# A change to a kernel

A Trainium2 kernel in Tile for eight cores. Each change is traced through the code before it is run; then its result is given, and at the end why.

## The inputs

From the reference program:

~~~python
D_MODEL = 1024
BATCH = 1
SEQ = 512
DEPTH = 1
PLE_DIM = 256
CONV_WIDTH = 1024
CONV_K = 3
N_HEADS = 4
QK_DIM = 1024
V_DIM = 2048
DK = QK_DIM // N_HEADS
DV = V_DIM // N_HEADS
CHUNK = 64
EPS = 1e-6
SPLIT_SIZES = (CONV_WIDTH, CONV_WIDTH, CONV_WIDTH, CONV_WIDTH,
               QK_DIM, QK_DIM, V_DIM, V_DIM, V_DIM, N_HEADS, N_HEADS,
               D_MODEL, D_MODEL)
N_IN = sum(SPLIT_SIZES)
SPLIT_POINTS = tuple(int(s) for s in np.cumsum(SPLIT_SIZES)[:-1])
kernel_name = "hybrid_shortconv_mlstm_gated_merge"
_drawn_inputs = setup_float32
def setup_float32(seed: int = 0) -> dict:
    key = jax.random.key(0)
    ks = jax.random.split(key, 16)
    nrm = jax.random.normal
    f32 = jnp.float32
    x = nrm(ks[0], (BATCH, SEQ, D_MODEL), f32)
    p = nrm(ks[1], (DEPTH, BATCH, SEQ, PLE_DIM), f32)
    g_mix = 1.0 + 0.02 * nrm(ks[2], (DEPTH, D_MODEL), f32)
    w_in = nrm(ks[3], (DEPTH, D_MODEL, N_IN), f32) * D_MODEL ** -0.5
    conv_w = nrm(ks[4], (DEPTH, CONV_K, CONV_WIDTH), f32) * CONV_K ** -0.5
    conv_b = 0.02 * nrm(ks[5], (DEPTH, CONV_WIDTH), f32)
    w_a_out = nrm(ks[6], (DEPTH, CONV_WIDTH, D_MODEL), f32) * CONV_WIDTH ** -0.5
    gb_noise = 0.1 * nrm(ks[7], (DEPTH, 2 * N_HEADS), f32)
    f_offset = jnp.concatenate([jnp.zeros((N_HEADS,), f32), jnp.linspace(3.0, 6.0, N_HEADS, dtype=f32)])
    b_gates = gb_noise + f_offset
    g_head = 1.0 + 0.02 * nrm(ks[8], (DEPTH, V_DIM), f32)
    w_b_out = nrm(ks[9], (DEPTH, V_DIM, D_MODEL), f32) * V_DIM ** -0.5
    w_o = nrm(ks[10], (DEPTH, D_MODEL, D_MODEL), f32) * D_MODEL ** -0.5
    g_ple = 1.0 + 0.02 * nrm(ks[11], (DEPTH, D_MODEL), f32)
    w_ple_gate = nrm(ks[12], (DEPTH, D_MODEL, D_MODEL), f32) * D_MODEL ** -0.5
    w_ple = nrm(ks[13], (DEPTH, PLE_DIM, D_MODEL), f32) * PLE_DIM ** -0.5
    g_final = 1.0 + 0.02 * nrm(ks[14], (D_MODEL,), f32)
    return {"x": x, "p": p, "g_mix": g_mix, "w_in": w_in, "conv_w": conv_w,
            "conv_b": conv_b, "w_a_out": w_a_out, "b_gates": b_gates,
            "g_head": g_head, "w_b_out": w_b_out, "w_o": w_o, "g_ple": g_ple,
            "w_ple_gate": w_ple_gate, "w_ple": w_ple, "g_final": g_final}
def setup_float32(seed=0):
    import zlib
    import numpy as np
    out = dict(_drawn_inputs(seed))
    spreads = {}
    factors = {'g_mix': 4.185,
     'conv_b': 44.696,
     'g_head': 64.0,
     'g_ple': 64.0,
     'g_final': 8.251,
     'p': 8.0,
     'w_ple_gate': 8.0,
     'w_ple': 8.0}
    for name, (base, spread) in spreads.items():
        noise = np.random.default_rng([zlib.crc32(name.encode()), seed]).standard_normal(out[name].shape)
        drawn = base * np.exp(spread * noise) if base else spread * noise
        out[name] = __import__('jax').numpy.asarray(drawn.astype(out[name].dtype))
    for name, factor in factors.items():
        out[name] = (out[name] * factor).astype(out[name].dtype)
    return out
def setup_inputs():
    return {k: jnp.asarray(v).astype(jnp.bfloat16) for k, v in setup_float32(0).items()}
~~~

## The kernel

This version passes the check below.

~~~python
import math
from contextlib import ExitStack
import concourse.bass as bass
from concourse import mybir
F32 = mybir.dt.float32
F16 = mybir.dt.float16
BF16 = mybir.dt.bfloat16
ACT = mybir.ActivationFunctionType
OP = mybir.AluOpType
AX = mybir.AxisListType
ALL = ("core_a", "core_b", "hbm")
S, D, KB, TB, TL = 512, 1024, 8, 4, 64
EPS = 1e-6
NF = 14
NWARM = 11
OFF = dict(xa=0, ba=1024, ca=2048, za=3072, q=4096, k=5120, v=6144, o=8192, zb=10240,
           gates=12288, ga=12296, gb=13320)
def input_shard_spec():
    return {
        "p": (None, None, ALL, None),
        "conv_w": (None, None, ALL),
        "conv_b": (None, ALL),
        "g_head": (None, ALL),
    }
def kernel(tc, ins, outs):
    nc = tc.nc
    pe, dve, act, pool, sp = nc.tensor, nc.vector, nc.scalar, nc.gpsimd, nc.sync
    ET = mybir.EngineType
    pid = nc.partition_id()
    hd = (pid >> 1).with_bounds(min_val=0, max_val=3)
    par = (pid & 1).with_bounds(min_val=0, max_val=1)
    out = outs[0]
    win = ins["w_in"][0].rearrange("(k p) n -> p k n", p=128)
    ALLC = [list(range(8))]
    def after(later, earlier):
        tc.add_manual_dep(later.ins, earlier.ins.name,
                          mybir.DependencyInfo(mybir.DependencyClass.Sync, mybir.DependencyReason.DATA),
                          reason="load order")
    with ExitStack() as st:
        cp = st.enter_context(tc.sbuf_pool(name="const", bufs=1))
        wp = st.enter_context(tc.sbuf_pool(name="wts", bufs=1))
        bp = st.enter_context(tc.sbuf_pool(name="big", bufs=1))
        kp = st.enter_context(tc.sbuf_pool(name="work", bufs=2))
        pp = st.enter_context(tc.psum_pool(name="psum", bufs=8))
        st.enter_context(tc.manual_schedule(engines={ET.PE, ET.SP, ET.DVE, ET.Activation}))
        w1 = ExitStack()
        w1p = w1.enter_context(tc.sbuf_pool(name="w1", bufs=1))
        def psum(shape=(128, 512), dt=F32):
            return pp.tile(list(shape), dt, name="ps", tag="ps")
        def ft(nm, shape=(128, S)):
            return kp.tile(list(shape), F32, name=nm, tag="f", bufs=NF)
        u_snd = bp.tile([128, 8, 2, TL], BF16, name="u_snd")
        u_rcv = bp.tile([128, 8, 2, TL], BF16, name="u_rcv")
        ya_snd = bp.tile([128, 8, TL], BF16, name="ya_snd")
        ya_rcv = bp.tile([128, 8, TL], BF16, name="ya_rcv")
        sg_snd = bp.tile([128, 8, 2, TL], BF16, name="sg_snd")
        sg_rcv = bp.tile([128, 8, 2, TL], BF16, name="sg_rcv")
        st_snd = bp.tile([128, TB], F32, name="st_snd")
        st_rcv = bp.tile([128, 8, TB], F32, name="st_rcv")
        o_snd = bp.tile([TL, D], BF16, name="o_snd")
        cst = ExitStack()
        cc = cst.enter_context(tc.collective(replica_groups=ALLC, sems=4,
                                            shared_outs=[u_rcv[:], ya_rcv[:], sg_rcv[:], st_rcv[:]]))
        xt = w1p.tile([128, TB, D], BF16, name="xt")
        for tb in range(TB):
            (sp if tb % 2 == 0 else act).dma_start(
                out=xt[:, tb, :], in_=ins["x"][0, tb * 128:(tb + 1) * 128, :])
        gmx = cp.tile([8, 128], BF16, name="gmx")
        act.dma_start(out=gmx[:], in_=ins["g_mix"][0].rearrange("(a b) -> a b", b=128))
        loads = []
        def chain(ins_, depth):
            if len(loads) >= depth:
                after(ins_, loads[-depth])
            loads.append(ins_)
        wv = w1p.tile([128, KB, 264], BF16, name="wv")
        sp.dma_start(out=wv[:, :, 0:256], in_=win[:, :, bass.ds(OFF["v"] + pid * 256, 256)])
        sp.dma_start(out=wv[:, :, 256:264], in_=win[:, :, OFF["gates"]:OFF["gates"] + 8])
        bgb = cp.tile([128, 8], BF16, name="bgb")
        sp.dma_start(out=bgb[:], in_=ins["b_gates"][0:1, :].to_broadcast([128, 8]))
        def load_w(nm, off, n):
            w = w1p.tile([128, KB, n], BF16, name="w_" + nm)
            chain(sp.dma_start(out=w[:], in_=win[:, :, bass.ds(off, n)]), 4)
            return w
        wk = load_w("k", OFF["k"] + hd * 256, 256)
        wq = load_w("q", OFF["q"] + hd * 256, 256)
        wo_ = load_w("o", OFF["o"] + pid * 256, 256)
        wzb = load_w("zb", OFF["zb"] + pid * 256, 256)
        vecs = cp.tile([128, 128], BF16, name="vecs")
        dve.memset(vecs[:], 0.0)
        sp.dma_start(out=vecs[0:8, :], in_=ins["g_ple"][0].rearrange("(a b) -> a b", b=128))
        sp.dma_start(out=vecs[8:11, :], in_=ins["conv_w"][0])
        sp.dma_start(out=vecs[11:12, :], in_=ins["conv_b"][:, :])
        sp.dma_start(out=vecs[12:14, :], in_=ins["g_head"][0].rearrange("(a b) -> a b", b=128))
        sp.dma_start(out=vecs[14:22, :], in_=ins["g_final"][:].rearrange("(a b) -> a b", b=128))
        GPLE, CW, CB, GH, GF = 0, 8, 11, 12, 14
        wcv = {n: load_w(n, OFF[n] + pid * 128, 128) for n in ("xa", "ca", "ba", "za")}
        wgg = load_w("gg", OFF["ga"] + par * 1024 + hd * 256, 256)
        pown = cp.tile([TL, 256], BF16, name="pown")
        sp.dma_start(out=pown[:], in_=ins["p"][0, 0])
        xown = bp.tile([128, D], BF16, name="xown")
        pool.memset(xown[TL:, :], 0.0)
        sp.dma_start(out=xown[0:TL, :], in_=ins["x"][0, bass.ds(pid * TL, TL), :])
        wple = wp.tile([128, 2, D], BF16, name="wple")
        chain(sp.dma_start(out=wple[:], in_=ins["w_ple"][0].rearrange("(k p) n -> p k n", p=128)), 3)
        def load_full(nm, src, kb):
            w = wp.tile([128, kb, D], BF16, name="f_" + nm)
            v = src.rearrange("(k p) n -> p k n", p=128)
            for i in range(kb):
                chain(sp.dma_start(out=w[:, i, :], in_=v[:, i, :]), 4)
            return w
        wb = load_full("wb", ins["w_b_out"][0], 16)
        wa = load_full("wa", ins["w_a_out"][0], 8)
        wo = load_full("wo", ins["w_o"][0], 8)
        wg = load_full("wg", ins["w_ple_gate"][0], 8)
        act.preload_act_table_set("natural_log_exp_and_others")
        warm = cp.tile([128, 512], BF16, name="warm")
        dve.memset(warm[:], 0.0)
        nhalf = cp.tile([128, 4], F32, name="nhalf")
        dve.memset(nhalf[:], -0.5)
        def ident(dt, nm):
            t = cp.tile([128, 128], dt, name=nm)
            dve.memset(t[:], 0.0)
            pool.affine_select(out=t[:], in_=t[:], compare_op=OP.not_equal, fill=1.0, base=0,
                               pattern=[[-1, 128]], channel_multiplier=1)
            return t
        idb = ident(BF16, "idb")
        id16 = ident(F16, "id16")
        id32 = ident(F32, "id32")
        mask = cp.tile([128, 128], F32, name="mask")
        dve.memset(mask[:], 0.0)
        pool.affine_select(out=mask[:], in_=mask[:], compare_op=OP.is_ge, fill=-1e30, base=0,
                           pattern=[[1, 128]], channel_multiplier=-1)
        ones32 = cp.tile([128, 512], F32, name="ones32")
        dve.memset(ones32[:], 1.0)
        onesb = cp.tile([128, 128], BF16, name="onesb")
        dve.memset(onesb[:], 1.0)
        d1 = kp.tile([128, TL], F32, name="d1", bufs=1)
        dve.memset(d1[:], 0.0)
        ups = kp.tile([128, S + 2], F32, name="ups", bufs=1)
        dve.memset(ups[:, 0:2], 0.0)
        wps = psum()
        def warmup(n):
            for i in range(n):
                pe.matmul(wps[:], lhsT=warm[:, 0:128], rhs=warm[:], start=True, stop=True)
        warmup(NWARM)
        gmp = psum((128, 8), BF16)
        pe.transpose(gmp[:], gmx[:], idb[0:8, 0:8])
        gmT = cp.tile([128, 8], F32, name="gmT")
        dve.tensor_copy(gmT[:], gmp[:])
        ss = kp.tile([128, TB], F32, name="ss", bufs=1)
        rr = kp.tile([128, TB], F32, name="rr", bufs=1)
        hT = bp.tile([128, KB, S], F16, name="hT")
        vsb = bp.tile([128, TB, 256], F16, name="vsb")
        gr = kp.tile([128, TB, 8], F32, name="gr", bufs=1)
        dgs = {}
        def sumsq(tb):
            junk = kp.tile([128, D], BF16, name="junk", tag="f", bufs=NF)
            act.activation(junk[:], xt[:, tb, :], ACT.Square, accum_out=ss[:, tb:tb + 1])
        def norm_r(tb):
            dve.tensor_scalar(rr[:, tb:tb + 1], ss[:, tb:tb + 1], 1.0 / D, EPS, op0=OP.mult, op1=OP.add)
            pool.tensor_tensor(rr[:, tb:tb + 1], rr[:, tb:tb + 1], nhalf[:, 0:1], op=OP.pow)
        def norm_d(tb):
            dgs[tb] = kp.tile([128, 128], F16, name="dg", bufs=4)
            dve.tensor_scalar(dgs[tb][:], id16[:], rr[:, tb:tb + 1], None, op0=OP.mult)
        def tr(tb, h):
            ps = psum((128, 4, 128))
            for k in range(4):
                kb = h * 4 + k
                pe.matmul(ps[:, k, :], lhsT=xt[:, tb, kb * 128:(kb + 1) * 128], rhs=dgs[tb][:],
                          start=True, stop=True)
            return ps
        def evac(tb, h, ps):
            if h == 0 or tb < 2:
                dve.tensor_tensor(hT[:, h * 4:h * 4 + 4, tb * 128:(tb + 1) * 128], ps[:],
                                  gmT[:, h * 4:h * 4 + 4].unsqueeze(2).to_broadcast([128, 4, 128]), op=OP.mult)
            else:
                for k in range(4):
                    act.activation(hT[:, h * 4 + k, tb * 128:(tb + 1) * 128], ps[:, k, :], ACT.Copy,
                                   scale=gmT[:, h * 4 + k:h * 4 + k + 1])
        def vproj(tb):
            ps = psum((128, 264))
            for kb in range(KB):
                pe.matmul(ps[:], lhsT=hT[:, kb, tb * 128:(tb + 1) * 128], rhs=wv[:, kb, :],
                          start=kb == 0, stop=kb == KB - 1)
            return ps
        def vevac(tb, ps):
            dve.tensor_tensor(gr[:, tb, :], ps[:, 256:264], bgb[:], op=OP.add)
            act.copy(vsb[:, tb, :], ps[:, 0:256])
        for tb in range(TB):
            sumsq(tb)
        norm_r(0)
        norm_d(0)
        t00, t01 = tr(0, 0), tr(0, 1)
        norm_r(1)
        evac(0, 0, t00)
        norm_d(1)
        t10, t11 = tr(1, 0), tr(1, 1)
        evac(0, 1, t01)
        norm_r(2)
        evac(1, 0, t10)
        norm_d(2)
        v0 = vproj(0)
        t20, t21 = tr(2, 0), tr(2, 1)
        evac(1, 1, t11)
        norm_r(3)
        evac(2, 0, t20)
        evac(2, 1, t21)
        norm_d(3)
        v1 = vproj(1)
        t30, t31 = tr(3, 0), tr(3, 1)
        vevac(0, v0)
        evac(3, 0, t30)
        evac(3, 1, t31)
        vevac(1, v1)
        vevac(2, vproj(2))
        vevac(3, vproj(3))
        def proj(w, j=0):
            ps = psum()
            for kb in range(KB):
                pe.matmul(ps[:], lhsT=w[:, kb, j * 128:(j + 1) * 128], rhs=hT[:, kb, :],
                          start=kb == 0, stop=kb == KB - 1)
            return ps
        il = kp.tile([128, 2, TB], F32, name="il", bufs=1)
        fr = kp.tile([128, TB], F32, name="fr", bufs=1)
        dve.tensor_copy(fr[:], gr[:, :, bass.ds(hd + 4, 1)].squeeze(2))
        dve.tensor_copy(il[:, 0, :], gr[:, :, bass.ds(hd, 1)].squeeze(2))
        fa = kp.tile([128, TB], F32, name="fa", bufs=1)
        act.activation(fa[:], fr[:], ACT.Abs)
        act.activation(fa[:], fa[:], ACT.Exp, scale=-1.0)
        act.activation(fa[:], fa[:], ACT.Ln, bias=1.0)
        dve.scalar_tensor_tensor(out=il[:, 1, :], in0=fr[:], scalar=0.0, in1=fa[:],
                                 op0=OP.min, op1=OP.subtract)
        qT = bp.tile([128, 2, S], F16, name="qT")
        kT = bp.tile([128, 2, S], F16, name="kT")
        act.copy(kT[:, 0, :], proj(wk, 0)[:])
        gps = [psum(), psum()]
        for gi in (1, 0):
            for tb in range(TB):
                pe.matmul(gps[gi][:, tb * 128:(tb + 1) * 128],
                          lhsT=il[:, gi, tb:tb + 1].to_broadcast([128, 128]), rhs=id32[:],
                          start=True, stop=True)
        Fc = ft("Fc")
        dve.tensor_tensor_scan(Fc[:], ones32[:], gps[1][:], 0.0, op0=OP.mult, op1=OP.add)
        g = ft("g")
        dve.tensor_tensor(g[:], gps[0][:], Fc[:], op=OP.subtract)
        M = ft("M")
        dve.tensor_tensor_scan(M[:], g[:], g[:], -3.0e38, op0=OP.max, op1=OP.max)
        act.copy(kT[:, 1, :], proj(wk, 1)[:])
        gc = kp.tile([128, TB], F32, name="gc", bufs=1)
        def diag_of(dst, src, j):
            jk = kp.tile([128, 128], F32, name="jk")
            dve.scalar_tensor_tensor(out=jk[:], in0=src[:, j * 128:(j + 1) * 128], scalar=1.0, in1=id32[:],
                                     op0=OP.mult, op1=OP.mult, accum_out=dst[:, j:j + 1])
        for j in range(TB):
            diag_of(gc, g, j)
        dve.tensor_scalar(gc[:], gc[:], -math.log(16.0), None, op0=OP.add)
        nM = ft("nM", (128, TB, 128))
        dve.tensor_tensor(nM[:], mask[:].unsqueeze(1).to_broadcast([128, TB, 128]),
                          M[:].rearrange("p (a b) -> p a b", b=128), op=OP.subtract)
        W = []
        for j in range(TB):
            w = ft("W%d" % j, (128, S - 128 * j))
            act.activation(w[:, 0:128], nM[:, j, :], ACT.Exp, bias=gc[:, j:j + 1])
            if j < TB - 1:
                act.activation(w[:, 128:], M[:, (j + 1) * 128:], ACT.Exp, bias=gc[:, j:j + 1], scale=-1.0)
            W.append(w)
        act.copy(qT[:, 0, :], proj(wq, 0)[:])
        dve.tensor_copy(qT[:, 1, :], proj(wq, 1)[:])
        P = []
        for j in range(TB):
            n = S - 128 * j
            sps = psum((128, n))
            for d in range(2):
                pe.matmul(sps[:], lhsT=kT[:, d, j * 128:(j + 1) * 128], rhs=qT[:, d, j * 128:],
                          start=d == 0, stop=d == 1)
            pj = kp.tile([128, n], BF16, name="P%d" % j, bufs=1)
            dve.tensor_tensor(pj[:], sps[:], W[j][:], op=OP.mult)
            P.append(pj)
        mm = ft("mm")
        dve.tensor_tensor(mm[:], Fc[:], M[:], op=OP.add)
        mc = kp.tile([128, TB], F32, name="mc", bufs=1)
        for j in range(TB):
            diag_of(mc, mm, j)
        em = kp.tile([128, TB], F32, name="em", bufs=1)
        act.activation(em[:], mc[:], ACT.Exp, scale=-1.0)
        vps = psum((128, 128), BF16)
        pe.transpose(vps[:], vecs[:], idb[:])
        vec = cp.tile([128, 24], F32, name="vec")
        dve.tensor_copy(vec[:], vps[:, 0:24])
        gh4 = cp.tile([128, 2], F32, name="gh4")
        dve.tensor_scalar(gh4[:], vec[:, GH:GH + 2], 0.25, None, op0=OP.mult)
        nps = [psum(), psum()]
        sqs = []
        for b in range(2):
            for j in range(TB):
                pe.matmul(nps[b][:, j * 128:], lhsT=vsb[:, j, b * 128:(b + 1) * 128], rhs=P[j][:],
                          start=j == 0, stop=j == TB - 1)
            sq = kp.tile([128, S], BF16, name="sq")
            act.activation(sq[:], nps[b][:], ACT.Square, scale=512.0 ** -0.5)
            sqs.append(sq)
        dps = psum((128, 2, TB))
        for tb in range(TB):
            for j in range(tb + 1):
                pe.matmul(dps[:, 0, tb:tb + 1], lhsT=P[j][:, (tb - j) * 128:(tb - j + 1) * 128], rhs=onesb[:, 0:1],
                          start=j == 0, stop=j == tb)
        da = kp.tile([128, TB], F32, name="da", bufs=1)
        act.activation(da[:], dps[:, 0, :], ACT.Abs)
        dve.tensor_tensor(da[:], da[:], em[:], op=OP.max)
        dm2 = kp.tile([128, TB], F32, name="dm2", bufs=1)
        dve.scalar_tensor_tensor(out=dm2[:], in0=da[:], scalar=0.5 * EPS, in1=da[:], op0=OP.mult, op1=OP.mult)
        to, tz, Bg = [None] * 2, [None] * 2, [None] * 2
        def gate_o(b):
            ps = proj(wo_, b)
            to[b] = ft("to")
            act.activation(to[b][:], ps[:], ACT.Tanh, scale=0.5)
        def gate_z(b):
            ps = proj(wzb, b)
            tz[b] = ft("tz")
            act.activation(tz[b][:], ps[:], ACT.Tanh, scale=0.5)
            A = ft("A")
            dve.scalar_tensor_tensor(out=A[:], in0=to[b][:], scalar=1.0, in1=ps[:], op0=OP.add, op1=OP.mult)
            dve.tensor_scalar(tz[b][:], tz[b][:], 1.0, gh4[:, b:b + 1], op0=OP.add, op1=OP.mult)
            Bg[b] = ft("Bt%d" % b)
            (pool if b == 0 else dve).tensor_tensor(Bg[b][:], A[:], tz[b][:], op=OP.mult)
        gate_o(0)
        qps = psum((128, TB))
        for tb in range(TB):
            for b in range(2):
                pe.matmul(qps[:, tb:tb + 1], lhsT=sqs[b][:, tb * 128:(tb + 1) * 128], rhs=onesb[:, 0:1],
                          start=b == 0, stop=b == 1)
        dve.tensor_tensor(st_snd[:], qps[:], dm2[:], op=OP.add)
        inc = cc.remote_dma_broadcast_einops(st_rcv[:], st_snd[:], remote_sem=cc.sems[0], repeat="R p c -> S p R c")
        cc.wait_inc(cc.sems[0], inc, acquire=[st_rcv[:]])
        gate_z(0)
        gate_o(1)
        rh = kp.tile([128, TB], F32, name="rh", bufs=1)
        h2 = (hd * 2).with_bounds(min_val=0, max_val=6)
        h3 = (hd * 2 + 1).with_bounds(min_val=1, max_val=7)
        dve.tensor_tensor(rh[:], st_rcv[:, bass.ds(h2, 1), :].squeeze(1), st_rcv[:, bass.ds(h3, 1), :].squeeze(1),
                          op=OP.add)
        pool.tensor_tensor(rh[:], rh[:], nhalf[:], op=OP.pow)
        rps = psum()
        for tb in range(TB):
            d32 = kp.tile([128, 128], F32, name="d32", bufs=4)
            dve.tensor_scalar(d32[:], id32[:], rh[:, tb:tb + 1], None, op0=OP.mult)
            pe.matmul(rps[:, tb * 128:(tb + 1) * 128], lhsT=ones32[:, 0:128], rhs=d32[:], start=True, stop=True)
        gate_z(1)
        rhb = ft("rhb")
        act.copy(rhb[:], rps[:])
        for b in range(2):
            nr = ft("nr")
            dve.tensor_tensor(nr[:], nps[b][:], rhb[:], op=OP.mult)
            dve.tensor_tensor(u_snd[:, :, b, :], nr[:].rearrange("p (s t) -> p s t", t=TL),
                              Bg[b][:].rearrange("p (s t) -> p s t", t=TL), op=OP.mult)
        inc = cc.remote_dma_broadcast_einops(u_rcv[:], u_snd[:], remote_sem=cc.sems[1],
                                             rearrange="R p S b t -> S p R b t")
        cc.wait_inc(cc.sems[1], inc, acquire=[u_rcv[:]])
        ps = proj(wcv["xa"])
        xa = ft("xa")
        act.copy(xa[:], ps[:])
        ps = proj(wcv["ca"])
        dve.tensor_tensor(ups[:, 2:], ps[:], xa[:], op=OP.mult)
        yc = ft("yc")
        pool.tensor_scalar(yc[:], ups[:, 0:S], vec[:, CW:CW + 1], vec[:, CB:CB + 1], op0=OP.mult, op1=OP.add)
        for j in (1, 2):
            dve.scalar_tensor_tensor(out=yc[:], in0=ups[:, j:j + S], scalar=vec[:, CW + j:CW + j + 1],
                                     in1=yc[:], op0=OP.mult, op1=OP.add)
        ps = proj(wcv["za"])
        tza = ft("tza")
        act.activation(tza[:], ps[:], ACT.Tanh, scale=0.5)
        dve.scalar_tensor_tensor(out=tza[:], in0=tza[:], scalar=1.0, in1=ps[:], op0=OP.add, op1=OP.mult)
        dve.scalar_tensor_tensor(out=tza[:], in0=tza[:], scalar=0.5, in1=yc[:], op0=OP.mult, op1=OP.mult)
        ps = proj(wcv["ba"])
        dve.tensor_tensor(ya_snd[:].rearrange("p s t -> p (s t)"), tza[:], ps[:], op=OP.mult)
        inc = cc.remote_dma_broadcast_einops(ya_rcv[:], ya_snd[:], remote_sem=cc.sems[2],
                                             rearrange="R p S t -> S p R t")
        cc.wait_inc(cc.sems[2], inc, acquire=[ya_rcv[:]])
        for j in range(2):
            ps = proj(wgg, j)
            tg = ft("tg")
            act.activation(tg[:], ps[:], ACT.Tanh, scale=0.5)
            dve.tensor_scalar(sg_snd[:, :, j, :], tg[:].rearrange("p (s t) -> p s t", t=TL), 0.5, 0.5,
                              op0=OP.mult, op1=OP.add)
        inc = cc.remote_dma_broadcast_einops(sg_rcv[:], sg_snd[:], remote_sem=cc.sems[3],
                                             rearrange="R p S j t -> S p R j t")
        cc.wait_inc(cc.sems[3], inc, acquire=[sg_rcv[:]])
        sgv = sg_rcv[:].rearrange("p (h g) j t -> p g h j t", g=2)
        dgf = cp.tile([128, KB, 128], BF16, name="dgf")
        for m in range(KB):
            dve.tensor_scalar(dgf[:, m, :], idb[:], vec[:, GF + m:GF + m + 1], None, op0=OP.mult)
        cst.close()
        w1.close()
        op_ = st.enter_context(tc.sbuf_pool(name="o", bufs=1, reuse_waits="tile"))
        o_rcv = op_.tile([TL, 8, D], BF16, name="o_rcv")
        c2 = st.enter_context(tc.collective(replica_groups=ALLC, sems=1, shared_outs=[o_rcv[:]]))
        H = 4
        def halves():
            return [psum((128, H, TL)) for _ in range(2)]
        ptp = psum((128, 2, TL), BF16)
        for j in range(2):
            pe.transpose(ptp[:, j, :], pown[:, j * 128:(j + 1) * 128], idb[0:TL, 0:TL])
        pT = kp.tile([128, 2, TL], BF16, name="pT", bufs=1)
        dve.tensor_copy(pT[:], ptp[:])
        x1p = halves()
        for m in range(KB):
            pe.matmul(x1p[m // H][:, m % H, :], lhsT=xown[:, m * 128:(m + 1) * 128], rhs=idb[:, 0:TL],
                      start=m % H == 0, stop=False, skip_group_check=True)
        plp = psum((128, KB, TL))
        for m in range(KB):
            for j in range(2):
                pe.matmul(plp[:, m, :], lhsT=wple[:, j, m * 128:(m + 1) * 128], rhs=pT[:, j, :],
                          start=j == 0, stop=j == 1)
        plh = ft("plh", (128, KB, TL))
        act.activation(plh[:], plp[:], ACT.Copy, scale=0.5)
        ybp = halves()
        for m in range(KB):
            for r in range(8):
                for b in range(2):
                    pe.matmul(ybp[m // H][:, m % H, :], lhsT=wb[:, r * 2 + b, m * 128:(m + 1) * 128],
                              rhs=u_rcv[:, r, b, :], start=r == 0 and b == 0, stop=r == 7 and b == 1)
        yap = halves()
        def mul_g(nm, src, gate, h):
            t = ft(nm, (128, H, TL))
            dve.tensor_tensor(t[:].rearrange("p (a j) t -> p a j t", j=2),
                              src[h][:].rearrange("p (a j) t -> p a j t", j=2),
                              sgv[:, gate, 2 * h:2 * h + 2], op=OP.mult)
            return t
        mg = [kp.tile([128, H, TL], BF16, name="mg%d" % h, bufs=1) for h in range(2)]
        m2 = [mul_g("m2%d" % h, ybp, 1, h) for h in range(2)]
        for m in range(KB):
            h = m // H
            for r in range(8):
                pe.matmul(yap[h][:, m % H, :], lhsT=wa[:, r, m * 128:(m + 1) * 128], rhs=ya_rcv[:, r, :],
                          start=r == 0, stop=r == 7)
            if m % H == H - 1:
                m1 = mul_g("m1%d" % h, yap, 0, h)
                dve.tensor_tensor(mg[h][:], m1[:], m2[h][:], op=OP.add)
        for h in range(2):
            for m in range(KB):
                for r in range(H):
                    pe.matmul(x1p[m // H][:, m % H, :], lhsT=wo[:, h * H + r, m * 128:(m + 1) * 128],
                              rhs=mg[h][:, r, :], start=False, stop=h == 1 and r == H - 1, skip_group_check=True)
        xg = [kp.tile([128, H, TL], BF16, name="xg%d" % h, bufs=1) for h in range(2)]
        sq1 = [kp.tile([128, H, TL], BF16, name="sq1%d" % h, bufs=1) for h in range(2)]
        xpl = [ft("xpl%d" % h, (128, H, TL)) for h in range(2)]
        zp = [psum((128, 2, TL)) for _ in range(4)]
        r1c = psum((TL, 1))
        r1b = psum((128, TL))
        r1 = kp.tile([TL, 1], F32, name="r1", bufs=1)
        r1s = kp.tile([128, TL], F32, name="r1s", bufs=1)
        def scale_x(h):
            dve.tensor_tensor(xg[h][:], x1p[h][:], vec[:, GPLE + h * H:GPLE + (h + 1) * H].unsqueeze(2)
                              .to_broadcast([128, H, TL]), op=OP.mult)
            act.activation(sq1[h][:], x1p[h][:], ACT.Square)
        def zmm(m, h):
            for r in range(H):
                pe.matmul(zp[m // 2][:, m % 2, :], lhsT=wg[:, h * H + r, m * 128:(m + 1) * 128],
                          rhs=xg[h][:, r, :], start=h == 0 and m % 2 == 0 and r == 0,
                          stop=h == 1 and r == H - 1, skip_group_check=True)
        scale_x(0)
        scale_x(1)
        for m in range(KB):
            zmm(m, 0)
        for m in range(KB):
            pe.matmul(r1c[:], lhsT=sq1[m // H][:, m % H, :], rhs=onesb[:, 0:1], start=m == 0, stop=m == KB - 1)
        dve.tensor_scalar(r1[:], r1c[:], 1.0 / D, EPS, op0=OP.mult, op1=OP.add)
        pool.tensor_tensor(r1[:], r1[:], nhalf[0:TL, 0:1], op=OP.pow)
        for h in (0, 1):
            dve.tensor_tensor(xpl[h][:], x1p[h][:], plh[:, h * H:(h + 1) * H, :], op=OP.add)
        dve.tensor_scalar(d1[0:TL, :], id32[0:TL, 0:TL], r1[:], None, op0=OP.mult)
        for m in range(KB):
            if m == 6:
                pe.matmul(r1b[:], lhsT=ones32[:, 0:128], rhs=d1[:], start=True, stop=True)
            zmm(m, 1)
        act.copy(r1s[:], r1b[:])
        zr = [kp.tile([128, 2, TL], F32, name="zr", bufs=4) for _ in range(4)]
        x2s = [kp.tile([128, 2, TL], BF16, name="x2", bufs=4) for _ in range(4)]
        sq2s = [kp.tile([128, 2, TL], BF16, name="sq2", bufs=4) for _ in range(4)]
        def z_a(i):
            dve.tensor_tensor(zr[i][:], zp[i][:], r1s[:].unsqueeze(1).to_broadcast([128, 2, TL]), op=OP.mult)
            act.activation(zr[i][:], zr[i][:], ACT.Tanh, scale=0.5)
        def z_b(i):
            dve.tensor_tensor(zr[i][:], zr[i][:], plh[:, 2 * i:2 * i + 2, :], op=OP.mult)
            dve.tensor_tensor(x2s[i][:], zr[i][:], xpl[i // 2][:, (i % 2) * 2:(i % 2) * 2 + 2, :], op=OP.add)
        def z_c(i):
            act.activation(sq2s[i][:], x2s[i][:], ACT.Square)
        z_a(0)
        z_a(1)
        z_b(0)
        z_a(2)
        z_c(0)
        z_b(1)
        z_a(3)
        z_c(1)
        z_b(2)
        z_c(2)
        z_b(3)
        z_c(3)
        otp = [psum((TL, 512)) for _ in range(2)]
        r2c = psum((TL, 1))
        for i in range(4):
            for j in range(2):
                m = 2 * i + j
                pe.matmul(otp[m // 4][:, (m % 4) * 128:(m % 4 + 1) * 128], lhsT=x2s[i][:, j, :], rhs=dgf[:, m, :],
                          start=True, stop=True)
            for j in range(2):
                pe.matmul(r2c[:], lhsT=sq2s[i][:, j, :], rhs=onesb[:, 0:1], start=i == 0 and j == 0,
                          stop=i == 3 and j == 1)
        r2 = kp.tile([TL, 1], F32, name="r2", bufs=1)
        dve.tensor_scalar(r2[:], r2c[:], 1.0 / D, EPS, op0=OP.mult, op1=OP.add)
        pool.tensor_tensor(r2[:], r2[:], nhalf[0:TL, 0:1], op=OP.pow)
        dve.tensor_scalar(o_snd[:, 0:512], otp[0][:], r2[:], None, op0=OP.mult)
        act.activation(o_snd[:, 512:], otp[1][:], ACT.Copy, scale=r2[:])
        inc = c2.remote_dma_broadcast_einops(o_rcv[:], o_snd[:], remote_sem=c2.sems[0], repeat="R p f -> S p R f")
        c2.wait_inc(c2.sems[0], inc, acquire=[o_rcv[:]])
        sp.dma_start(out=out[0].rearrange("(r p) f -> p r f", p=TL), in_=o_rcv[:])
~~~

## The check

Each version is built for the chip and then run in the instruction-level simulator with its race detector on. The run must end, and the outputs must be finite and agree with the reference within bounds. A version can fail by a data race, a semaphore race, a deadlock, NaN or inf, wrong values, a read of memory that it has not written, or a refusal by the build. The simulator fills memory that was never written with NaN and refuses most reads of bytes that still belong to an earlier tile. Tile gives a tile its slot at its first write; tiles of one tag take their slots in the order in which the code first writes them, while other ready work may be reordered; a deadlock over slots is found when the kernel is built. The race detector takes semaphore waits and drains, with what follows from them, as order. Queue order serves between TensorE's matmuls and transposes, except in the row-tile case below; on another engine it does not order a compute instruction's write after an earlier compute instruction's read, whatever the distance. It also counts as data races, when nothing orders them, two engines on one PSUM bank and 32-partition quadrant, reads included; two matmuls from different row tiles of one tiling mode into one bank and quadrant; and two Pool instructions in which different Q7 cores both read or both write the same 16 partitions, the cores being counted from each operand's start partition. A wait on an engine's compute instruction covers its earlier compute instructions. Most reads of SBUF or PSUM bytes last written under another tensor's name are refused, padding included.

## Change 1, to the kernel above

~~~diff
--- before.py
+++ after.py
@@ -2,6 +2,7 @@
 from contextlib import ExitStack
 import concourse.bass as bass
 from concourse import mybir
+from concourse.libnrt import PhysicalAddress, get_dma_mask_from_physical, logical_to_physical_core_id
 F32 = mybir.dt.float32
 F16 = mybir.dt.float16
 BF16 = mybir.dt.bfloat16
@@ -15,6 +16,12 @@
 NWARM = 11
 OFF = dict(xa=0, ba=1024, ca=2048, za=3072, q=4096, k=5120, v=6144, o=8192, zb=10240,
            gates=12288, ga=12296, gb=13320)
+def peer(arm, r):
+    phys = logical_to_physical_core_id(arm.logical - arm.logical % 8 + r, arm.node_id_4, trn_type="TRN2")
+    return PhysicalAddress.from_phys(phys), get_dma_mask_from_physical(int(arm) % 128, phys)
+def send(cc, sem, arm, r, dst, src):
+    pa, mask = peer(arm, r)
+    cc.remote_dma(dst, src, remote_sem=sem, pid=pa.pnc, routing_id=pa.rid, dma_engine_mask=mask)
 def input_shard_spec():
     return {
         "p": (None, None, ALL, None),
@@ -27,6 +34,7 @@
     pe, dve, act, pool, sp = nc.tensor, nc.vector, nc.scalar, nc.gpsimd, nc.sync
     ET = mybir.EngineType
     pid = nc.partition_id()
+    spid = sp.partition_id()
     hd = (pid >> 1).with_bounds(min_val=0, max_val=3)
     par = (pid & 1).with_bounds(min_val=0, max_val=1)
     out = outs[0]
@@ -58,9 +66,10 @@
         st_snd = bp.tile([128, TB], F32, name="st_snd")
         st_rcv = bp.tile([128, 8, TB], F32, name="st_rcv")
         o_snd = bp.tile([TL, D], BF16, name="o_snd")
+        qk = bp.tile([128, 2, 2, S], F16, name="qk")
         cst = ExitStack()
-        cc = cst.enter_context(tc.collective(replica_groups=ALLC, sems=4,
-                                            shared_outs=[u_rcv[:], ya_rcv[:], sg_rcv[:], st_rcv[:]]))
+        cc = cst.enter_context(tc.collective(replica_groups=ALLC, sems=5,
+                                            shared_outs=[qk[:], u_rcv[:], ya_rcv[:], sg_rcv[:], st_rcv[:]]))
         xt = w1p.tile([128, TB, D], BF16, name="xt")
         for tb in range(TB):
             (sp if tb % 2 == 0 else act).dma_start(
@@ -81,8 +90,7 @@
             w = w1p.tile([128, KB, n], BF16, name="w_" + nm)
             chain(sp.dma_start(out=w[:], in_=win[:, :, bass.ds(off, n)]), 4)
             return w
-        wk = load_w("k", OFF["k"] + hd * 256, 256)
-        wq = load_w("q", OFF["q"] + hd * 256, 256)
+        wqk = load_w("qk", OFF["q"] + par * 1024 + hd * 256, 256)
         wo_ = load_w("o", OFF["o"] + pid * 256, 256)
         wzb = load_w("zb", OFF["zb"] + pid * 256, 256)
         vecs = cp.tile([128, 128], BF16, name="vecs")
@@ -130,6 +138,10 @@
         dve.memset(mask[:], 0.0)
         pool.affine_select(out=mask[:], in_=mask[:], compare_op=OP.is_ge, fill=-1e30, base=0,
                            pattern=[[1, 128]], channel_multiplier=-1)
+        tri = cp.tile([128, 128], F32, name="tri")
+        dve.memset(tri[:], 1.0)
+        pool.affine_select(out=tri[:], in_=tri[:], compare_op=OP.is_ge, fill=0.0, base=0,
+                           pattern=[[1, 128]], channel_multiplier=-1)
         ones32 = cp.tile([128, 512], F32, name="ones32")
         dve.memset(ones32[:], 1.0)
         onesb = cp.tile([128, 128], BF16, name="onesb")
@@ -142,11 +154,11 @@
         def warmup(n):
             for i in range(n):
                 pe.matmul(wps[:], lhsT=warm[:, 0:128], rhs=warm[:], start=True, stop=True)
-        warmup(NWARM)
+        warmup(9)
         gmp = psum((128, 8), BF16)
         pe.transpose(gmp[:], gmx[:], idb[0:8, 0:8])
         gmT = cp.tile([128, 8], F32, name="gmT")
-        dve.tensor_copy(gmT[:], gmp[:])
+        warmup(2)
         ss = kp.tile([128, TB], F32, name="ss", bufs=1)
         rr = kp.tile([128, TB], F32, name="rr", bufs=1)
         hT = bp.tile([128, KB, S], F16, name="hT")
@@ -190,27 +202,30 @@
             sumsq(tb)
         norm_r(0)
         norm_d(0)
+        dve.tensor_copy(gmT[:], gmp[:])
         t00, t01 = tr(0, 0), tr(0, 1)
+        for i in range(4):
+            pe.matmul(wps[:, 0:256], lhsT=warm[:, 0:128], rhs=warm[:, 0:256], start=True, stop=True)
         norm_r(1)
         evac(0, 0, t00)
         norm_d(1)
         t10, t11 = tr(1, 0), tr(1, 1)
+        norm_r(2)
         evac(0, 1, t01)
-        norm_r(2)
-        evac(1, 0, t10)
         norm_d(2)
         v0 = vproj(0)
         t20, t21 = tr(2, 0), tr(2, 1)
+        evac(1, 0, t10)
+        norm_r(3)
         evac(1, 1, t11)
-        norm_r(3)
+        norm_d(3)
+        t30, t31 = tr(3, 0), tr(3, 1)
+        v1 = vproj(1)
         evac(2, 0, t20)
         evac(2, 1, t21)
-        norm_d(3)
-        v1 = vproj(1)
-        t30, t31 = tr(3, 0), tr(3, 1)
-        vevac(0, v0)
         evac(3, 0, t30)
         evac(3, 1, t31)
+        vevac(0, v0)
         vevac(1, v1)
         vevac(2, vproj(2))
         vevac(3, vproj(3))
@@ -230,33 +245,41 @@
         act.activation(fa[:], fa[:], ACT.Ln, bias=1.0)
         dve.scalar_tensor_tensor(out=il[:, 1, :], in0=fr[:], scalar=0.0, in1=fa[:],
                                  op0=OP.min, op1=OP.subtract)
-        qT = bp.tile([128, 2, S], F16, name="qT")
-        kT = bp.tile([128, 2, S], F16, name="kT")
-        act.copy(kT[:, 0, :], proj(wk, 0)[:])
+        def qkproj(j):
+            (act.copy if j == 0 else dve.tensor_copy)(qk[:, bass.ds(par, 1), j, :].squeeze(1), proj(wqk, j)[:])
+        qkproj(0)
+        fps = psum((128, TB))
+        for tb in range(TB):
+            pe.matmul(fps[:, tb:tb + 1], lhsT=tri[:], rhs=il[:, 1, tb:tb + 1], start=True, stop=tb == 0)
+            for j in range(tb):
+                pe.matmul(fps[:, tb:tb + 1], lhsT=ones32[:, 0:128], rhs=il[:, 1, j:j + 1], start=False,
+                          stop=j == tb - 1)
         gps = [psum(), psum()]
         for gi in (1, 0):
             for tb in range(TB):
                 pe.matmul(gps[gi][:, tb * 128:(tb + 1) * 128],
                           lhsT=il[:, gi, tb:tb + 1].to_broadcast([128, 128]), rhs=id32[:],
                           start=True, stop=True)
+        Fcol = kp.tile([128, TB], F32, name="Fcol", bufs=1)
+        dve.tensor_copy(Fcol[:], fps[:])
+        gc = kp.tile([128, TB], F32, name="gc", bufs=1)
+        dve.scalar_tensor_tensor(out=gc[:], in0=il[:, 0, :], scalar=-math.log(16.0), in1=Fcol[:],
+                                 op0=OP.add, op1=OP.subtract)
         Fc = ft("Fc")
         dve.tensor_tensor_scan(Fc[:], ones32[:], gps[1][:], 0.0, op0=OP.mult, op1=OP.add)
         g = ft("g")
         dve.tensor_tensor(g[:], gps[0][:], Fc[:], op=OP.subtract)
         M = ft("M")
         dve.tensor_tensor_scan(M[:], g[:], g[:], -3.0e38, op0=OP.max, op1=OP.max)
-        act.copy(kT[:, 1, :], proj(wk, 1)[:])
-        gc = kp.tile([128, TB], F32, name="gc", bufs=1)
-        def diag_of(dst, src, j):
-            jk = kp.tile([128, 128], F32, name="jk")
-            dve.scalar_tensor_tensor(out=jk[:], in0=src[:, j * 128:(j + 1) * 128], scalar=1.0, in1=id32[:],
-                                     op0=OP.mult, op1=OP.mult, accum_out=dst[:, j:j + 1])
-        for j in range(TB):
-            diag_of(gc, g, j)
-        dve.tensor_scalar(gc[:], gc[:], -math.log(16.0), None, op0=OP.add)
         nM = ft("nM", (128, TB, 128))
         dve.tensor_tensor(nM[:], mask[:].unsqueeze(1).to_broadcast([128, TB, 128]),
                           M[:].rearrange("p (a b) -> p a b", b=128), op=OP.subtract)
+        qkproj(1)
+        for arm in tc.SwitchCoreId([ET.Pool], n=128):
+            me = arm.logical % 8
+            send(cc, cc.sems[4], arm, me ^ 1, qk[:, me & 1], qk[:, me & 1])
+            cc.wait_inc(cc.sems[4], bin(peer(arm, me ^ 1)[1]).count("1"), acquire=[qk[:]])
+        qT, kT = qk[:, 0], qk[:, 1]
         W = []
         for j in range(TB):
             w = ft("W%d" % j, (128, S - 128 * j))
@@ -264,8 +287,36 @@
             if j < TB - 1:
                 act.activation(w[:, 128:], M[:, (j + 1) * 128:], ACT.Exp, bias=gc[:, j:j + 1], scale=-1.0)
             W.append(w)
-        act.copy(qT[:, 0, :], proj(wq, 0)[:])
-        dve.tensor_copy(qT[:, 1, :], proj(wq, 1)[:])
+        Mcol = kp.tile([128, TB], F32, name="Mcol", bufs=1)
+        for j in range(TB):
+            jk = kp.tile([128, 128], F32, name="jk")
+            dve.scalar_tensor_tensor(out=jk[:], in0=M[:, j * 128:(j + 1) * 128], scalar=1.0, in1=id32[:],
+                                     op0=OP.mult, op1=OP.mult, accum_out=Mcol[:, j:j + 1])
+        dve.tensor_tensor(Mcol[:], Mcol[:], Fcol[:], op=OP.add)
+        em = kp.tile([128, TB], F32, name="em", bufs=1)
+        act.activation(em[:], Mcol[:], ACT.Exp, scale=-1.0)
+        vps = psum((128, 128), BF16)
+        pe.transpose(vps[:], vecs[:], idb[:])
+        vec = cp.tile([128, 24], F32, name="vec")
+        dve.tensor_copy(vec[:], vps[:, 0:24])
+        gh4 = cp.tile([128, 2], F32, name="gh4")
+        dve.tensor_scalar(gh4[:], vec[:, GH:GH + 2], 0.25, None, op0=OP.mult)
+        to, tz, Bg = [None] * 2, [None] * 2, [None] * 2
+        def gate_o(b):
+            ps = proj(wo_, b)
+            to[b] = ft("to")
+            act.activation(to[b][:], ps[:], ACT.Tanh, scale=0.5)
+        def gate_z(b):
+            ps = pz if b else proj(wzb, b)
+            tz[b] = ft("tz")
+            act.activation(tz[b][:], ps[:], ACT.Tanh, scale=0.5)
+            A = ft("A")
+            dve.scalar_tensor_tensor(out=A[:], in0=to[b][:], scalar=1.0, in1=ps[:], op0=OP.add, op1=OP.mult)
+            dve.tensor_scalar(tz[b][:], tz[b][:], 1.0, gh4[:, b:b + 1], op0=OP.add, op1=OP.mult)
+            Bg[b] = ft("Bt%d" % b)
+            pool.tensor_tensor(Bg[b][:], A[:], tz[b][:], op=OP.mult)
+        gate_o(0)
+        gate_z(0)
         P = []
         for j in range(TB):
             n = S - 128 * j
@@ -276,19 +327,7 @@
             pj = kp.tile([128, n], BF16, name="P%d" % j, bufs=1)
             dve.tensor_tensor(pj[:], sps[:], W[j][:], op=OP.mult)
             P.append(pj)
-        mm = ft("mm")
-        dve.tensor_tensor(mm[:], Fc[:], M[:], op=OP.add)
-        mc = kp.tile([128, TB], F32, name="mc", bufs=1)
-        for j in range(TB):
-            diag_of(mc, mm, j)
-        em = kp.tile([128, TB], F32, name="em", bufs=1)
-        act.activation(em[:], mc[:], ACT.Exp, scale=-1.0)
-        vps = psum((128, 128), BF16)
-        pe.transpose(vps[:], vecs[:], idb[:])
-        vec = cp.tile([128, 24], F32, name="vec")
-        dve.tensor_copy(vec[:], vps[:, 0:24])
-        gh4 = cp.tile([128, 2], F32, name="gh4")
-        dve.tensor_scalar(gh4[:], vec[:, GH:GH + 2], 0.25, None, op0=OP.mult)
+        gate_o(1)
         nps = [psum(), psum()]
         sqs = []
         for b in range(2):
@@ -308,21 +347,7 @@
         dve.tensor_tensor(da[:], da[:], em[:], op=OP.max)
         dm2 = kp.tile([128, TB], F32, name="dm2", bufs=1)
         dve.scalar_tensor_tensor(out=dm2[:], in0=da[:], scalar=0.5 * EPS, in1=da[:], op0=OP.mult, op1=OP.mult)
-        to, tz, Bg = [None] * 2, [None] * 2, [None] * 2
-        def gate_o(b):
-            ps = proj(wo_, b)
-            to[b] = ft("to")
-            act.activation(to[b][:], ps[:], ACT.Tanh, scale=0.5)
-        def gate_z(b):
-            ps = proj(wzb, b)
-            tz[b] = ft("tz")
-            act.activation(tz[b][:], ps[:], ACT.Tanh, scale=0.5)
-            A = ft("A")
-            dve.scalar_tensor_tensor(out=A[:], in0=to[b][:], scalar=1.0, in1=ps[:], op0=OP.add, op1=OP.mult)
-            dve.tensor_scalar(tz[b][:], tz[b][:], 1.0, gh4[:, b:b + 1], op0=OP.add, op1=OP.mult)
-            Bg[b] = ft("Bt%d" % b)
-            (pool if b == 0 else dve).tensor_tensor(Bg[b][:], A[:], tz[b][:], op=OP.mult)
-        gate_o(0)
+        pz = proj(wzb, 1)
         qps = psum((128, TB))
         for tb in range(TB):
             for b in range(2):
@@ -331,20 +356,27 @@
         dve.tensor_tensor(st_snd[:], qps[:], dm2[:], op=OP.add)
         inc = cc.remote_dma_broadcast_einops(st_rcv[:], st_snd[:], remote_sem=cc.sems[0], repeat="R p c -> S p R c")
         cc.wait_inc(cc.sems[0], inc, acquire=[st_rcv[:]])
-        gate_z(0)
-        gate_o(1)
+        gate_z(1)
+        ps = proj(wcv["xa"])
+        xa = ft("xa")
+        act.copy(xa[:], ps[:])
+        ps = proj(wcv["ca"])
         rh = kp.tile([128, TB], F32, name="rh", bufs=1)
         h2 = (hd * 2).with_bounds(min_val=0, max_val=6)
         h3 = (hd * 2 + 1).with_bounds(min_val=1, max_val=7)
         dve.tensor_tensor(rh[:], st_rcv[:, bass.ds(h2, 1), :].squeeze(1), st_rcv[:, bass.ds(h3, 1), :].squeeze(1),
                           op=OP.add)
         pool.tensor_tensor(rh[:], rh[:], nhalf[:], op=OP.pow)
+        dve.tensor_tensor(ups[:, 2:], ps[:], xa[:], op=OP.mult)
+        yc = ft("yc")
+        dve.tensor_scalar(yc[:], ups[:, 0:S], vec[:, CW:CW + 1], vec[:, CB:CB + 1], op0=OP.mult, op1=OP.add)
+        d32 = [kp.tile([128, 128], F32, name="d32", bufs=4) for _ in range(TB)]
+        for tb in range(TB):
+            dve.tensor_scalar(d32[tb][:], id32[:], rh[:, tb:tb + 1], None, op0=OP.mult)
+        ps = proj(wcv["za"])
         rps = psum()
         for tb in range(TB):
-            d32 = kp.tile([128, 128], F32, name="d32", bufs=4)
-            dve.tensor_scalar(d32[:], id32[:], rh[:, tb:tb + 1], None, op0=OP.mult)
-            pe.matmul(rps[:, tb * 128:(tb + 1) * 128], lhsT=ones32[:, 0:128], rhs=d32[:], start=True, stop=True)
-        gate_z(1)
+            pe.matmul(rps[:, tb * 128:(tb + 1) * 128], lhsT=ones32[:, 0:128], rhs=d32[tb][:], start=True, stop=True)
         rhb = ft("rhb")
         act.copy(rhb[:], rps[:])
         for b in range(2):
@@ -355,26 +387,26 @@
         inc = cc.remote_dma_broadcast_einops(u_rcv[:], u_snd[:], remote_sem=cc.sems[1],
                                              rearrange="R p S b t -> S p R b t")
         cc.wait_inc(cc.sems[1], inc, acquire=[u_rcv[:]])
-        ps = proj(wcv["xa"])
-        xa = ft("xa")
-        act.copy(xa[:], ps[:])
-        ps = proj(wcv["ca"])
-        dve.tensor_tensor(ups[:, 2:], ps[:], xa[:], op=OP.mult)
-        yc = ft("yc")
-        pool.tensor_scalar(yc[:], ups[:, 0:S], vec[:, CW:CW + 1], vec[:, CB:CB + 1], op0=OP.mult, op1=OP.add)
+        tza = ft("tza")
+        act.activation(tza[:], ps[:], ACT.Tanh, scale=0.5)
+        dve.scalar_tensor_tensor(out=tza[:], in0=tza[:], scalar=1.0, in1=ps[:], op0=OP.add, op1=OP.mult)
         for j in (1, 2):
             dve.scalar_tensor_tensor(out=yc[:], in0=ups[:, j:j + S], scalar=vec[:, CW + j:CW + j + 1],
                                      in1=yc[:], op0=OP.mult, op1=OP.add)
-        ps = proj(wcv["za"])
-        tza = ft("tza")
-        act.activation(tza[:], ps[:], ACT.Tanh, scale=0.5)
-        dve.scalar_tensor_tensor(out=tza[:], in0=tza[:], scalar=1.0, in1=ps[:], op0=OP.add, op1=OP.mult)
         dve.scalar_tensor_tensor(out=tza[:], in0=tza[:], scalar=0.5, in1=yc[:], op0=OP.mult, op1=OP.mult)
         ps = proj(wcv["ba"])
         dve.tensor_tensor(ya_snd[:].rearrange("p s t -> p (s t)"), tza[:], ps[:], op=OP.mult)
         inc = cc.remote_dma_broadcast_einops(ya_rcv[:], ya_snd[:], remote_sem=cc.sems[2],
                                              rearrange="R p S t -> S p R t")
         cc.wait_inc(cc.sems[2], inc, acquire=[ya_rcv[:]])
+        ptp = psum((128, 2, TL), BF16)
+        for j in range(2):
+            pe.transpose(ptp[:, j, :], pown[:, j * 128:(j + 1) * 128], idb[0:TL, 0:TL])
+        pT = kp.tile([128, 2, TL], BF16, name="pT", bufs=1)
+        dve.tensor_copy(pT[:], ptp[:])
+        dgf = cp.tile([128, KB, 128], BF16, name="dgf")
+        for m in range(KB):
+            dve.tensor_scalar(dgf[:, m, :], idb[:], vec[:, GF + m:GF + m + 1], None, op0=OP.mult)
         for j in range(2):
             ps = proj(wgg, j)
             tg = ft("tg")
@@ -385,9 +417,6 @@
                                              rearrange="R p S j t -> S p R j t")
         cc.wait_inc(cc.sems[3], inc, acquire=[sg_rcv[:]])
         sgv = sg_rcv[:].rearrange("p (h g) j t -> p g h j t", g=2)
-        dgf = cp.tile([128, KB, 128], BF16, name="dgf")
-        for m in range(KB):
-            dve.tensor_scalar(dgf[:, m, :], idb[:], vec[:, GF + m:GF + m + 1], None, op0=OP.mult)
         cst.close()
         w1.close()
         op_ = st.enter_context(tc.sbuf_pool(name="o", bufs=1, reuse_waits="tile"))
@@ -396,11 +425,6 @@
         H = 4
         def halves():
             return [psum((128, H, TL)) for _ in range(2)]
-        ptp = psum((128, 2, TL), BF16)
-        for j in range(2):
-            pe.transpose(ptp[:, j, :], pown[:, j * 128:(j + 1) * 128], idb[0:TL, 0:TL])
-        pT = kp.tile([128, 2, TL], BF16, name="pT", bufs=1)
-        dve.tensor_copy(pT[:], ptp[:])
         x1p = halves()
         for m in range(KB):
             pe.matmul(x1p[m // H][:, m % H, :], lhsT=xown[:, m * 128:(m + 1) * 128], rhs=idb[:, 0:TL],
@@ -511,6 +535,15 @@
         pool.tensor_tensor(r2[:], r2[:], nhalf[0:TL, 0:1], op=OP.pow)
         dve.tensor_scalar(o_snd[:, 0:512], otp[0][:], r2[:], None, op0=OP.mult)
         act.activation(o_snd[:, 512:], otp[1][:], ACT.Copy, scale=r2[:])
-        inc = c2.remote_dma_broadcast_einops(o_rcv[:], o_snd[:], remote_sem=c2.sems[0], repeat="R p f -> S p R f")
-        c2.wait_inc(c2.sems[0], inc, acquire=[o_rcv[:]])
-        sp.dma_start(out=out[0].rearrange("(r p) f -> p r f", p=TL), in_=o_rcv[:])
+        for arm in tc.SwitchCoreId([ET.Pool], n=128):
+            me = arm.logical % 8
+            send(c2, c2.sems[0], arm, 0, o_rcv[:, me], o_snd[:])
+            if me == 0:
+                n = 0
+                for r in range(8):
+                    n += bin(get_dma_mask_from_physical(
+                        logical_to_physical_core_id(arm.logical + r, arm.node_id_4, trn_type="TRN2"),
+                        int(arm) % 128)).count("1")
+                c2.wait_inc(c2.sems[0], n, acquire=[o_rcv[:]])
+        with tc.If(spid == 0):
+            sp.dma_start(out=out[0].rearrange("(r p) f -> p r f", p=TL), in_=o_rcv[:])
~~~

### Trace

1. Hunks in order.
- Helpers `peer` and `send` address one core's remote DMA. `spid` is the core id on SP.
- `qk` [128,2,2,512] F16 (4096 B) joins the collective's `shared_outs`; `sems` goes from 4 to 5.
- `wqk` replaces `wk` and `wq` in w1. `tri` is a new F32 constant.
- Warmup is split 9 + 2. Four extra `wps` matmuls follow `tr(0, ..)`, and the `gmT` copy, norms and evacuations are reordered.
- `qkproj`, `fps`, `Fcol` and a new `gc` arrive; `diag_of(gc, ..)` goes. A pairwise exchange uses sems[4].
- `Mcol`/`em`, `vps`, `gh4`, `gate_o` and `gate_z` move ahead of the scores. `pz` is projected early, and both `Bg` products are on Pool.
- The xa, ca and za projections and first conv tap (now DVE) move ahead of `rps`; `d32` becomes a list of four. `ptp`, `pT` and `dgf` move up.
- The final broadcast becomes a send to core 0, with the store under `tc.If(spid == 0)`.

2. Which columns does `wqk` hold? The offset is 4096 + par·1024 + hd·256. Core 0 loads q at 4096 and core 1 loads k at 5120, both for head 0; core 7 loads k at 5120 + 768. `qkproj` writes `qk[:, bass.ds(par, 1), j, :]`, so slot 0 is q and slot 1 is k, matching `qT, kT = qk[:, 0], qk[:, 1]`. The partner `me ^ 1` has the same hd and sends its own slot into the same slot index. Every byte of `qk` is thus written under that name: half locally, half by the peer.

3. Can the exchange leave before the local copies finish? `send` reads `qk[:, me & 1]`, covering j = 0 (ScalarE) and j = 1 (VectorE). Both are traced earlier with a register-held index into the same tile, so the send depends on both. The incoming write covers the other slot, which no local instruction writes. The score matmuls come after `cc.wait_inc(cc.sems[4], .., acquire=[qk[:]])`. Ordered on the printed lines.

4. Does the sems[4] count fit? Only one core sends to each receiver, and no other line uses sems[4]. The wait takes the popcount of the mask me→me^1, whereas the arriving increments follow the mask me^1→me. The two cores are a pair, so equal counts are expected; the mask function's body is not shown. At the end the wait sums masks r→0 over eight senders, in the direction in which `send` forms them. The self-send of core 0 is included (r = 0).

5. `fps`: `tri` keeps 1 where f − p ≥ 0, so lhsT=tri gives sums over p ≤ f, an inclusive prefix sum. Column tb then adds ones-sums of blocks j < tb. For tb = 0 there is one matmul with start and stop; for tb = 3 there are four, the last with stop at j = 2. Does start on column 1 damage column 0? It clears has_written over the bank, but the Trainium skill's PSUM page says that bits and not data are cleared, and column 0 is already complete. Each column finishes before the next begins. `gc` = (i − log 16) − F, the old diagonal of g with the same constant. `Mcol` + `Fcol` is the old diagonal of Fc + M. Values agree.

6. PSUM slots, eight. First writes run wps, gmp, t00, t01, t10, t11, v0, t20, then t21 as ninth. For t21, gmp is freed by the `gmT` copy, wps after its last four matmuls, and t00 by `evac(0, 0)`. `gmT` is copied before any evacuation reads it. t30 needs `norm_d(3)`, which follows `evac(1, 1, t11)` in VectorE order, and that needs t11 only. Before v1 the live tiles are at most v0, t20, t21, t30, t31. v2 waits for evacuations that sit ahead of `vevac(0, v0)` on both VectorE and ScalarE. No cycle.

7. Later tiles: qk0, fps, gps pair, qk1, vps, o0, z0, four sps, o1, nps pair, dps, pz, qps, xa, ca, za, rps. At rps, nps pair, pz, ca and za may live (dps, qps and xa drain without it): five before rps. `pz` frees in `gate_z(1)`, which stands before the read of `st_rcv`. ca waits for `rh`, which needs the stats exchange; that needs only qps and dm2, issued earlier everywhere. No slot cycle.

8. Tag "f", 14 slots: four junk, Fc, g, M, nM, W0–W3, to, tz make 14; A is the fifteenth and takes a dead junk slot. Bt0, to, tz, A, Bt1 follow into junk, Fc and g slots. W slots free after P, by the time xa, yc, rhb, nr and tza are needed. `d32` has four buffers for four tiles. Closes.

9. Does Pool block? Its stream has the exchange wait before `Bg[0]`. The partner's send needs its own projections, which need nothing from Pool after the norms. `Bg` operands are SBUF tiles, so Pool's lack of PSUM access is respected. `gate_z(0)` never evaluates `pz`; `gate_z(1)` runs after its assignment.

10. Moved reads: `vec` is now made before the gates; its `vecs` loads were issued long before. `yc` reads `ups[:, 0:S]` after the memset of 0:2 and the product into 2:. Both yc steps are on VectorE, and Tile inserts the wait there. `ptp` needs `pown` and `idb`, both ready. `za`'s PSUM tile is read by ScalarE then VectorE under Tile's same-bank serialization. Space: `qk` equals old qT + kT (4096 B), w1 loses 4096 B, `tri` adds 512 B.

11. Final send: `o_rcv[:, me]` is [64, 1024], as is `o_snd`. Eight disjoint slices fill `o_rcv` on core 0, and the acquire there precedes the store. Could a send hit core 0 while w1 bytes are live? `c2` with its `shared_outs` is still opened after `w1.close()` as before. Cores 1–7 neither wait nor store. Whether the check reads their `out` is not on any printed line; core 0 alone writes all 512 rows. The store on SP is guarded by SP's own id, and on other cores nothing reads the unwritten `o_rcv`.

12. Weighing: no certain fault was found. The riskiest new access is the peer's write into `qk`, closed by the `acquire=[qk[:]]` wait. Remaining doubts are the mask symmetry and output coverage on the other cores. The forecast is that the version passes.

Verdict before the run: it passes the check (chance of passing: 77 in 100).

### Result

The version passed the check.

## Why change 1 passed

A near version read memory that it had not written, or went out of bounds:

~~~text
concourse.bass_interp.WorkerFailure: Worker process crashed during simulation: 3 (exit code 1), 5 (exit code 1)
Worker 3 raised RuntimeError: Attempt to read data for sbuf tensor o_rcv_987 (id: 113) accessed memory that's potentially conflicting with
- xt_134 (line 72, id: 16)
- wv_141 (line 83, id: 18)
- w_qk_146 (line 89, id: 20)
~~~

From that version to this one:

~~~diff
--- before.py
+++ after.py
@@ -35,4 +35,5 @@
     ET = mybir.EngineType
     pid = nc.partition_id()
+    spid = sp.partition_id()
     hd = (pid >> 1).with_bounds(min_val=0, max_val=3)
     par = (pid & 1).with_bounds(min_val=0, max_val=1)
@@ -545,3 +546,4 @@
                         int(arm) % 128)).count("1")
                 c2.wait_inc(c2.sems[0], n, acquire=[o_rcv[:]])
-        sp.dma_start(out=out[0].rearrange("(r p) f -> p r f", p=TL), in_=o_rcv[:])
+        with tc.If(spid == 0):
+            sp.dma_start(out=out[0].rearrange("(r p) f -> p r f", p=TL), in_=o_rcv[:])
~~~

The weak place is the final gather. The old broadcast filled all eight slices of `o_rcv` on every core. Now each core runs `send(c2, c2.sems[0], arm, 0, o_rcv[:, me], o_snd[:])`, so only core 0's copy is filled, and only the `me == 0` arm declares the wait with `acquire=[o_rcv[:]]`. On cores 1 to 7 nothing ever writes `o_rcv`.

The line that keeps this right is `with tc.If(spid == 0):` around the store, with `spid = sp.partition_id()` giving SP its own id. Cores 1 to 7 skip the read.

The near version lacks exactly those lines: every core ran `sp.dma_start(..., in_=o_rcv[:])`. Workers 3 and 5 crashed, and worker 3's message names a read for `o_rcv_987` that meets `xt_134`, `wv_141` and `w_qk_146`. Those are tiles of the closed w1 pool whose space `o_rcv` reuses, still the last named owners of bytes that no send had overwritten.

The deciding rule comes from the check and the message: most reads of SBUF or PSUM bytes last written under another tensor's name are refused, and the store's read of `o_rcv` is one of them. In the kernel before the change, the broadcast to every core protected the unconditional store. On core 0 the eight sends fill `o_rcv`, and the store, a later read of an acquired buffer, waits for the count.

On a chip. No chip run of this version is shown, and a pass in the simulator leaves that open.

The trace in hindsight. The forecast was right. Step 11 decided it: all eight slices reach core 0, the acquire precedes its store, and SP's own id guards that store; "on other cores nothing reads the unwritten `o_rcv`" is the protection that the near version lacked. Step 12 nevertheless ranked the peer's write into `qk` as the riskiest access.

Step 9 asks whether Pool blocks and is false in "Its stream has the exchange wait before `Bg[0]`": `cc.wait_inc` here executes nothing and holds no engine; later accesses of `qk` wait.

The pass settles, in the simulator, the equal mask counts of step 4 and the output coverage left open in steps 11 and 12.

To carry over. When a broadcast to all cores becomes a send to one core, check that every later read of the receive buffer is confined to that core, above all where the buffer reuses the space of a closed pool.
